# Start-up of the first feed-forward block: packed input and weight load, RMS statistics taken from the row-major residual, and PSUM banks for the first two chunks

A Trainium2 kernel in Tile, reviewed for correctness before it was run.

## The reference

~~~python
import math
import jax, jax.numpy as jnp
from jax import lax
import numpy as np
D_MODEL = 1024
BATCH = 1
SEQ = 256
DEPTH = 2
PLE_DIM = 256
BLOCK = 128
EPS = 1e-6
ROPE_THETA = 10000.0
MLA_HEADS = 8
MLA_Q_LORA = 384
MLA_KV_LORA = 256
MLA_NOPE = 64
MLA_ROPE = 32
MLA_V = 64
MLA_IN = MLA_Q_LORA + MLA_KV_LORA + MLA_ROPE
MLA_OUT = MLA_HEADS * MLA_V
DIFF_HEADS = 4
DIFF_QK = 64
DIFF_V = 2 * DIFF_QK
DIFF_QK_W = DIFF_HEADS * 2 * DIFF_QK
DIFF_IN = 2 * DIFF_QK_W + DIFF_HEADS * DIFF_V
DIFF_OUT = DIFF_HEADS * DIFF_V
SB_HEADS = 8
SB_DIM = 64
SB_W = SB_HEADS * SB_DIM
SB_IN = 3 * SB_W
SB_OUT = SB_W
D_IN = MLA_IN + DIFF_IN + SB_IN
N_BRANCH = 3
D_FF = 2816
kernel_name = "hybrid_mla_diff_stickbreak_macaron_ple"
def rms_norm(x, g):
    xf = x.astype(jnp.float32)
    y = xf * lax.rsqrt(jnp.mean(xf * xf, axis=-1, keepdims=True) + EPS)
    return (y * g.astype(jnp.float32)).astype(x.dtype)
def swiglu(x, w1, w3, w2):
    return (jax.nn.silu(x @ w1) * (x @ w3)) @ w2
def rope(x, pos):
    half = x.shape[-1] // 2
    freqs = 1.0 / (ROPE_THETA ** (jnp.arange(half, dtype=jnp.float32) / half))
    ang = pos.astype(jnp.float32)[:, None] * freqs[None, :]
    cos = jnp.cos(ang)[:, None, :]
    sin = jnp.sin(ang)[:, None, :]
    xf = x.astype(jnp.float32)
    x1, x2 = xf[..., :half], xf[..., half:]
    return jnp.concatenate([x1 * cos - x2 * sin, x2 * cos + x1 * sin], axis=-1).astype(x.dtype)
def to_blocks(t):
    b, s = t.shape[:2]
    t = t.reshape((b, s // BLOCK, BLOCK) + t.shape[2:])
    return jnp.moveaxis(t, 1, 0)
def from_blocks(t):
    t = jnp.moveaxis(t, 0, 1)
    return t.reshape((t.shape[0], t.shape[1] * t.shape[2]) + t.shape[3:])
def mla_branch(z, g_cq, g_ckv, w_uq, w_ukv, pos, blk_ids):
    b, s, _ = z.shape
    c_q = z[..., :MLA_Q_LORA]
    c_kv = z[..., MLA_Q_LORA:MLA_Q_LORA + MLA_KV_LORA]
    k_rope = z[..., MLA_Q_LORA + MLA_KV_LORA:]
    q = (rms_norm(c_q, g_cq) @ w_uq).reshape(b, s, MLA_HEADS, MLA_NOPE + MLA_ROPE)
    q_nope = q[..., :MLA_NOPE]
    q_rope = rope(q[..., MLA_NOPE:], pos)
    kv = (rms_norm(c_kv, g_ckv) @ w_ukv).reshape(b, s, MLA_HEADS, MLA_NOPE + MLA_V)
    k_nope, v = kv[..., :MLA_NOPE], kv[..., MLA_NOPE:]
    k_rope = rope(k_rope[:, :, None, :], pos)[:, :, 0, :]
    scale = (MLA_NOPE + MLA_ROPE) ** -0.5
    def block(args):
        qn, qr, blk = args
        qpos = blk * BLOCK + jnp.arange(BLOCK)
        sc = (jnp.einsum('bqhd,bkhd->bhqk', qn, k_nope)
              + jnp.einsum('bqhr,bkr->bhqk', qr, k_rope)).astype(jnp.float32) * scale
        sc = jnp.where(pos[None, :] <= qpos[:, None], sc, -jnp.inf)
        pr = jax.nn.softmax(sc, axis=-1).astype(v.dtype)
        return jnp.einsum('bhqk,bkhd->bqhd', pr, v)
    o = from_blocks(lax.map(block, (to_blocks(q_nope), to_blocks(q_rope), blk_ids)))
    return o.reshape(b, s, MLA_OUT)
def diff_branch(z, lq1, lk1, lq2, lk2, g_subln, lam_init, pos, blk_ids):
    b, s, _ = z.shape
    q = z[..., :DIFF_QK_W].reshape(b, s, DIFF_HEADS, 2, DIFF_QK)
    k = z[..., DIFF_QK_W:2 * DIFF_QK_W].reshape(b, s, DIFF_HEADS, 2, DIFF_QK)
    v = z[..., 2 * DIFF_QK_W:].reshape(b, s, DIFF_HEADS, DIFF_V)
    f32 = jnp.float32
    lam = (jnp.exp(jnp.sum(lq1.astype(f32) * lk1.astype(f32)))
           - jnp.exp(jnp.sum(lq2.astype(f32) * lk2.astype(f32))) + lam_init)
    head_idx = jnp.arange(1, DIFF_HEADS + 1, dtype=f32)
    slopes = jnp.exp2(-8.0 * head_idx / DIFF_HEADS)
    scale = DIFF_QK ** -0.5
    def block(args):
        qb, blk = args
        qpos = blk * BLOCK + jnp.arange(BLOCK)
        dist = (qpos[:, None] - pos[None, :]).astype(f32)
        bias = -slopes[:, None, None] * dist
        sc = jnp.einsum('bqhcd,bkhcd->bchqk', qb, k).astype(f32) * scale + bias
        sc = jnp.where(dist >= 0, sc, -jnp.inf)
        pr = jax.nn.softmax(sc, axis=-1)
        a = (pr[:, 0] - lam * pr[:, 1]).astype(v.dtype)
        return jnp.einsum('bhqk,bkhd->bqhd', a, v)
    o = from_blocks(lax.map(block, (to_blocks(q), blk_ids)))
    o = rms_norm(o, g_subln) * (1.0 - lam_init)
    return o.reshape(b, s, DIFF_OUT)
def stick_breaking_branch(z, pos, blk_ids):
    b, s, _ = z.shape
    q = z[..., :SB_W].reshape(b, s, SB_HEADS, SB_DIM)
    k = z[..., SB_W:2 * SB_W].reshape(b, s, SB_HEADS, SB_DIM)
    v = z[..., 2 * SB_W:].reshape(b, s, SB_HEADS, SB_DIM)
    scale = SB_DIM ** -0.5
    def block(args):
        qb, blk = args
        qpos = blk * BLOCK + jnp.arange(BLOCK)
        logits = jnp.einsum('bqhd,bkhd->bhqk', qb, k).astype(jnp.float32) * scale
        strict = pos[None, :] < qpos[:, None]
        log_beta = jax.nn.log_sigmoid(logits)
        log_1m = jnp.where(strict, jax.nn.log_sigmoid(-logits), 0.0)
        suffix = lax.cumsum(log_1m, axis=3, reverse=True) - log_1m
        w = jnp.where(strict, jnp.exp(log_beta + suffix), 0.0).astype(v.dtype)
        return jnp.einsum('bhqk,bkhd->bqhd', w, v)
    o = from_blocks(lax.map(block, (to_blocks(q), blk_ids)))
    return o.reshape(b, s, SB_OUT)
def hybrid_mixer(u, w_in, g_cq, g_ckv, w_uq, w_ukv, lq1, lk1, lq2, lk2, g_subln,
                 w_o_mla, w_o_diff, w_o_sb, w_branch_gate, w_out, lam_init):
    b, s, _ = u.shape
    pos = jnp.arange(s)
    blk_ids = jnp.arange(s // BLOCK)
    z = u @ w_in
    z_mla = z[..., :MLA_IN]
    z_diff = z[..., MLA_IN:MLA_IN + DIFF_IN]
    z_sb = z[..., MLA_IN + DIFF_IN:]
    y_mla = mla_branch(z_mla, g_cq, g_ckv, w_uq, w_ukv, pos, blk_ids)
    y_diff = diff_branch(z_diff, lq1, lk1, lq2, lk2, g_subln, lam_init, pos, blk_ids)
    y_sb = stick_breaking_branch(z_sb, pos, blk_ids)
    gates = jax.nn.sigmoid(u @ w_branch_gate).reshape(b, s, N_BRANCH, D_MODEL)
    merged = (gates[:, :, 0] * (y_mla @ w_o_mla)
              + gates[:, :, 1] * (y_diff @ w_o_diff)
              + gates[:, :, 2] * (y_sb @ w_o_sb))
    return merged @ w_out
def setup_inputs(seed: int = 0) -> dict:
    key = jax.random.key(seed)
    counter = [0]
    def nk():
        counter[0] += 1
        return jax.random.fold_in(key, counter[0])
    def dense(shape, fan_in, gain=1.0):
        return jax.random.normal(nk(), shape, jnp.float32) * (gain * fan_in ** -0.5)
    def norm_gain(shape):
        return 1.0 + 0.02 * jax.random.normal(nk(), shape, jnp.float32)
    def small(shape, std):
        return std * jax.random.normal(nk(), shape, jnp.float32)
    L = DEPTH
    return {
        "x": jax.random.normal(nk(), (BATCH, SEQ, D_MODEL), jnp.float32),
        "p": jax.random.normal(nk(), (DEPTH, BATCH, SEQ, PLE_DIM), jnp.float32),
        "g_ffn1": norm_gain((L, D_MODEL)),
        "w1_a": dense((L, D_MODEL, D_FF), D_MODEL),
        "w3_a": dense((L, D_MODEL, D_FF), D_MODEL),
        "w2_a": dense((L, D_FF, D_MODEL), D_FF),
        "g_mix": norm_gain((L, D_MODEL)),
        "w_in": dense((L, D_MODEL, D_IN), D_MODEL),
        "g_cq": norm_gain((L, MLA_Q_LORA)),
        "g_ckv": norm_gain((L, MLA_KV_LORA)),
        "w_uq": dense((L, MLA_Q_LORA, MLA_HEADS * (MLA_NOPE + MLA_ROPE)), MLA_Q_LORA),
        "w_ukv": dense((L, MLA_KV_LORA, MLA_HEADS * (MLA_NOPE + MLA_V)), MLA_KV_LORA),
        "lambda_q1": small((L, DIFF_QK), 0.1),
        "lambda_k1": small((L, DIFF_QK), 0.1),
        "lambda_q2": small((L, DIFF_QK), 0.1),
        "lambda_k2": small((L, DIFF_QK), 0.1),
        "g_subln": norm_gain((L, DIFF_V)),
        "w_o_mla": dense((L, MLA_OUT, D_MODEL), MLA_OUT),
        "w_o_diff": dense((L, DIFF_OUT, D_MODEL), DIFF_OUT),
        "w_o_sb": dense((L, SB_OUT, D_MODEL), SB_OUT),
        "w_branch_gate": dense((L, D_MODEL, N_BRANCH * D_MODEL), D_MODEL),
        "w_out": dense((L, D_MODEL, D_MODEL), D_MODEL),
        "g_ffn2": norm_gain((L, D_MODEL)),
        "w1_b": dense((L, D_MODEL, D_FF), D_MODEL),
        "w3_b": dense((L, D_MODEL, D_FF), D_MODEL),
        "w2_b": dense((L, D_FF, D_MODEL), D_FF),
        "g_ple": norm_gain((L, D_MODEL)),
        "w_ple_gate": dense((L, D_MODEL, D_MODEL), D_MODEL),
        "w_ple_proj": dense((L, PLE_DIM, D_MODEL), PLE_DIM),
        "g_final": norm_gain((D_MODEL,)),
    }
def reference(x, p, g_ffn1, w1_a, w3_a, w2_a, g_mix, w_in, g_cq, g_ckv, w_uq, w_ukv,
              lambda_q1, lambda_k1, lambda_q2, lambda_k2, g_subln, w_o_mla, w_o_diff, w_o_sb,
              w_branch_gate, w_out, g_ffn2, w1_b, w3_b, w2_b, g_ple, w_ple_gate, w_ple_proj,
              g_final):
    h = x
    for i in range(DEPTH):
        lam_init = 0.8 - 0.6 * math.exp(-0.3 * i)
        h = h + 0.5 * swiglu(rms_norm(h, g_ffn1[i]), w1_a[i], w3_a[i], w2_a[i])
        u = rms_norm(h, g_mix[i])
        h = h + hybrid_mixer(u, w_in[i], g_cq[i], g_ckv[i], w_uq[i], w_ukv[i],
                             lambda_q1[i], lambda_k1[i], lambda_q2[i], lambda_k2[i], g_subln[i],
                             w_o_mla[i], w_o_diff[i], w_o_sb[i], w_branch_gate[i], w_out[i],
                             lam_init)
        h = h + 0.5 * swiglu(rms_norm(h, g_ffn2[i]), w1_b[i], w3_b[i], w2_b[i])
        ple_gate = jax.nn.sigmoid(rms_norm(h, g_ple[i]) @ w_ple_gate[i])
        h = h + ple_gate * (p[i] @ w_ple_proj[i])
    return rms_norm(h, g_final)
_drawn_inputs = setup_inputs
def setup_inputs(seed=0):
    import zlib
    import numpy as np
    out = dict(_drawn_inputs(seed))
    spreads = {}
    factors = {'g_ffn1': 5.132,
     'g_mix': 3.113,
     'g_cq': 8.0,
     'g_ckv': 8.0,
     'lambda_q1': 3.227,
     'lambda_k1': 3.032,
     'lambda_k2': 2.76,
     'g_subln': 6.808,
     'g_ffn2': 6.514,
     'g_ple': 8.0,
     'g_final': 2.756}
    for name, (base, spread) in spreads.items():
        noise = np.random.default_rng([zlib.crc32(name.encode()), seed]).standard_normal(out[name].shape)
        drawn = base * np.exp(spread * noise) if base else spread * noise
        out[name] = __import__('jax').numpy.asarray(drawn.astype(out[name].dtype))
    for name, factor in factors.items():
        out[name] = (out[name] * factor).astype(out[name].dtype)
    return out
~~~

## The kernel before

This version passed the check below.

Parts that the change does not touch are left out, as marked.

~~~python
import math
from contextlib import ExitStack
import concourse.bass as bass
import concourse.tile as tile
from concourse import mybir
from concourse._compat import with_exitstack
F32 = mybir.dt.float32
F32R = mybir.dt.float32r
AF = mybir.ActivationFunctionType
ALU = mybir.AluOpType
PSUM = bass.MemoryType.PSUM
P = 128
L = 2
S = 256
TB = S // P
D = 1024
KT = D // P
FF = 2816
FC = 256
NFC = FF // FC
EPS = 1e-6
NEG = -1.0e30
MLA_H, DIFF_H, SB_H = 8, 4, 8
ROPE_T = 10000.0
SLOPE = [2.0 ** (-8.0 * (j + 1) / DIFF_H) for j in range(DIFF_H)]
U = 1024
@with_exitstack
def trunk(ctx: ExitStack, tc: tile.TileContext, a: dict, out: bass.AP):
    nc = tc.nc
    V, A, G, PE = nc.vector, nc.scalar, nc.gpsimd, nc.tensor
    cp = ctx.enter_context(tc.tile_pool(name="cp", bufs=1))
    wp = ctx.enter_context(tc.tile_pool(name="wp", bufs=1))
    sp = ctx.enter_context(tc.tile_pool(name="sp", bufs=6))
    ps = ctx.enter_context(tc.tile_pool(name="ps", bufs=2, space=PSUM))
    n_tile = [0]
    def nm(s):
        n_tile[0] += 1
        return f"{s}_{n_tile[0]}"
    def const(name, shape):
        t = cp.tile(shape, F32, tag=name, name=name)
        tc.keep_in_program_order(nc.sync.dma_start(t, a[name]))
        return t
    cp.tile([P, 96], F32, tag="pad", name="pad")
    xhi = cp.tile([P, TB, KT, P], F32R, tag="xhi", name="xhi")
    xlo = cp.tile([P, TB, KT, P], F32R, tag="xlo", name="xlo")
    h = [cp.tile([P, D], F32, tag=f"h{tb}", name=f"h{tb}") for tb in range(TB)]
    cp.tile([P, 32], F32, tag="pad2", name="pad2")
    A.preload_act_table_set("silu_and_others")
    gcol = const("gcol", [P, L, 4, KT])
    late = [
        ("gmla", [P, L, 5]), ("gsub", [P, L]), ("ropec", [P, TB, 32]), ("ropes", [P, TB, 32]),
        ("lamv", [P, L, 4, 64]), ("maskm", [P, 384]), ("biasd", [P, 384]), ("masks", [P, 384]), ("tri", [P, P]),
    ]
    ones = cp.tile([P, P], F32, tag="ones", name="ones")
    G.memset(ones, 1.0)
    nones = cp.tile([P, P], F32R, tag="nones", name="nones")
    A.mul(nones, ones, -1.0)
    mhalf = cp.tile([P, 1], F32, tag="mhalf", name="mhalf")
    G.memset(mhalf, -0.5)
    def load(src, n=U, pool=None, step=U):
        raw = wp.tile([P, U], F32, tag="raw", name=nm("raw"), bufs=4)
        if pool is None:
            hi = wp.tile([P, U], F32R, tag="whi", name=nm("whi"), bufs=7)
            lo = wp.tile([P, U], F32R, tag="wlo", name=nm("wlo"), bufs=7)
        else:
            hi = pool.tile([P, U], F32R, tag="whi", name=nm("whi"), bufs=4)
            lo = pool.tile([P, U], F32R, tag="wlo", name=nm("wlo"), bufs=4)
        for i in range(0, n, step):
            c = slice(i, min(i + step, n))
            nc.sync.dma_start(raw[:, c], src[:, c])
            A.copy(hi[:, c], raw[:, c])
            V.tensor_tensor(out=lo[:, c], in0=raw[:, c], in1=hi[:, c].bitcast(F32), op=ALU.subtract)
        return hi, lo
    def behind(ins, table):
        order = mybir.DependencyInfo(mybir.DependencyClass.NoSync, mybir.DependencyReason.DATA)
        tc.add_manual_dep(ins.ins, table.ins.name, order, reason="behind")
    def mm3(o, lhs, rhs, first, last):
        PE.matmul(o, lhs[0], rhs[0], start=first, stop=False)
        PE.matmul(o, lhs[0], rhs[1], start=False, stop=False)
        PE.matmul(o, lhs[1], rhs[0], start=False, stop=last)
    def bank(tag, bufs):
        return ps.tile([P, 512], F32, tag=tag, name=nm(tag), bufs=bufs)
    def bank_mm():
        return bank("mm", 2)
    def bank_tr():
        return bank("tr", 2)
    def bank_acc():
        return bank("acc", 4)
    def x_at(tb, kt):
        return xhi[:, tb, kt, :], xlo[:, tb, kt, :]
    def small(name, w=1):
        return sp.tile([P, w], F32, tag=f"sm{w}", name=nm(name), bufs=12)
    def scratch():
        return sp.tile([P, 512], F32, tag="xg", name=nm("xg"), bufs=2)
    def rsqrt_mean(ss, d):
        m = small("ms")
        G.tensor_scalar(out=m, in0=ss, scalar1=1.0 / d, scalar2=EPS, op0=ALU.mult, op1=ALU.add)
        r = sp.tile([P, 1], F32, tag="rr", name=nm("r"), bufs=24)
        G.tensor_tensor(out=r, in0=m, in1=mhalf, op=ALU.pow)
        return r
    def split_T(t, hi, lo):
        A.copy(hi, t)
        V.tensor_tensor(out=lo, in0=t, in1=hi.bitcast(F32), op=ALU.subtract)
    def split_g(src, hi, lo, g):
        A.activation(hi, src, AF.Copy, scale=g)
        V.scalar_tensor_tensor(
            out=lo, in0=src, scalar=g, in1=hi.bitcast(F32), op0=ALU.mult, op1=ALU.subtract,
        )
    def norm_T(tb, g):
        for n in range(2):
            t = bank_tr()
            for j in range(4):
                k = 4 * n + j
                PE.transpose(t[:, j * P : (j + 1) * P], h[tb][:, k * P : (k + 1) * P], ident)
            xg = scratch()
            x4 = xg.rearrange("p (j t) -> p j t", j=4)
            gb = g[:, 4 * n : 4 * n + 4, None].to_broadcast([P, 4, P])
            V.tensor_tensor(out=x4, in0=t.rearrange("p (j t) -> p j t", j=4), in1=gb, op=ALU.mult)
            split_T(x4, xhi[:, tb, 4 * n : 4 * n + 4, :], xlo[:, tb, 4 * n : 4 * n + 4, :])
    def norm_r(tb, cuts=(0, 512, D)):
        n = len(cuts) - 1
        ss = small("ss", n)
        for i in range(n):
            junk = sp.tile([P, 512], F32, tag="junk", name=nm("junk"), bufs=1)
            w = cuts[i + 1] - cuts[i]
            A.activation(junk[:, :w], h[tb][:, cuts[i] : cuts[i + 1]], AF.Square, accum_out=ss[:, i : i + 1])
        part = ss[:, 0:1]
        for i in range(1, n - 1):
            t = small("ss1")
            G.tensor_tensor(out=t, in0=part, in1=ss[:, i : i + 1], op=ALU.add)
            part = t
        t = small("ss1")
        G.tensor_scalar(out=t, in0=part, scalar1=1.0 / D, scalar2=EPS, op0=ALU.mult, op1=ALU.add)
        m = small("ms")
        G.tensor_scalar(out=m, in0=ss[:, n - 1 : n], scalar1=1.0 / D, scalar2=t, op0=ALU.mult, op1=ALU.add)
        rr = sp.tile([P, 1], F32, tag="rr", name=nm("r"), bufs=24)
        G.tensor_tensor(out=rr, in0=m, in1=mhalf, op=ALU.pow)
        return rr
    pend = []
    def settle():
        while pend:
            pend.pop()()
    def ffn(li, w13, w2, r, g, first=False, aside=None):
        with tc.tile_pool(name=nm("fp"), bufs=3) as fp:
            if first:
                sq, un0 = start(fp)
            acc = []
            ffT = {}
            def up(c):
                nonlocal r
                un = un0 if first and c == 0 else [load(w13[li, c, i]) for i in range(4)]
                fhi = fp.tile([P, 2, S], F32R, tag="fhi", name=nm("fhi"), bufs=4)
                flo = fp.tile([P, 2, S], F32R, tag="flo", name=nm("flo"), bufs=4)
                ffT[c] = (fhi, flo)
                prs = []
                for tb in range(TB):
                    o = bank_mm()
                    for kt in range(KT):
                        w = [x[:, (kt % 2) * 512 : (kt % 2) * 512 + 512] for x in un[kt // 2]]
                        mm3(o, x_at(tb, kt), w, kt == 0, kt == KT - 1)
                        if kt == 1:
                            settle()
                    if r is None:
                        r = start_r(sq)
                    act = fp.tile([P, FC], F32, tag="act", name=nm("act"))
                    A.activation(act, o[:, :FC], AF.Silu, scale=r[tb])
                    pr = fp.tile([P, FC], F32, tag="pr", name=nm("pr"), bufs=4)
                    V.scalar_tensor_tensor(
                        out=pr, in0=o[:, FC:], scalar=r[tb], in1=act, op0=ALU.mult, op1=ALU.mult
                    )
                    prs.append(pr)
                return prs
            def turn(c, prs):
                fhi, flo = ffT[c]
                t = bank_tr()
                for tb in range(TB):
                    for j in range(2):
                        PE.transpose(t[:, j * S + tb * P : j * S + (tb + 1) * P], prs[tb][:, j * P : (j + 1) * P], ident)
                split_T(t.rearrange("p (j t) -> p j t", j=2), fhi, flo)
            def load2(cs):
                return {c: [load(w2[li, 2 * c + j]) for j in range(2)] for c in cs}
            def down(cs, un, tb, n):
                for c in cs:
                    for j in range(2):
                        kt = 2 * c + j
                        f = [x[:, j, tb * P : (tb + 1) * P] for x in ffT[c]]
                        w = [x[:, n * 512 : (n + 1) * 512] for x in un[c][j]]
                        mm3(acc[2 * tb + n], f, w, kt == 0, kt == 2 * NFC - 1)
            prs = {}
            for c in range(NFC):
                prs[c] = up(c)
                if first and c == 1:
                    soon()
                if first and c == 3:
                    later()
                if c == 5 and aside is not None:
                    aside()
                if c == 1:
                    acc.extend(bank_acc() for _ in range(4))
                if c >= 1:
                    turn(c - 1, prs[c - 1])
                if c >= 2:
                    un = load2([c - 2])
                    for tb in range(TB):
                        for n in range(2):
                            down([c - 2], un, tb, n)
            turn(NFC - 1, prs[NFC - 1])
            cs = [NFC - 2, NFC - 1]
            un = load2(cs)
            ro = []
            for tb in range(TB):
                for n in range(2):
                    down(cs, un, tb, n)
                    hn = h[tb][:, n * 512 : (n + 1) * 512]
                    V.scalar_tensor_tensor(
                        out=hn, in0=acc[2 * tb + n], scalar=0.5, in1=hn, op0=ALU.mult, op1=ALU.add
                    )
                    if tb == 1 and n == 0:
                        norm_T(0, g)
                ro.append(norm_r(tb))
            pend.append(lambda: norm_T(1, g))
            return ro
    def mixer(li, r, g_next):
        with tc.tile_pool(name=nm("xp"), bufs=1) as xp, tc.tile_pool(name=nm("tp"), bufs=2) as tp:
            HALF = (slice(0, P), slice(P, 3 * P))
            TOK = (slice(0, P), slice(P, 2 * P))
            made = {}
            def make_rbc():
                rbc = xp.tile([P, S], F32, tag="rbc", name=nm("rbc"))
                o = bank_tr()
                for tb in range(TB):
                    dg = scratch()[:, :P]
                    V.tensor_scalar_mul(dg, ident, r[tb])
                    PE.matmul(o[:, TOK[tb]], ones, dg, start=True, stop=True)
                A.copy(rbc, o[:, :S])
                made["rbc"] = rbc
            def make_lam():
                dots = small("dots", 2)
                j64 = sp.tile([P, 64], F32, tag="j64", name=nm("j64"), bufs=2)
                for i in range(2):
                    V.tensor_tensor(out=j64, in0=lamv[:, li, 2 * i, :], in1=lamv[:, li, 2 * i + 1, :], op=ALU.mult)
                    V.reduce_sum(dots[:, i : i + 1], j64, axis=mybir.AxisListType.X)
                ex = small("ex", 2)
                A.activation(ex, dots, AF.Exp)
                lam = sp.tile([P, 1], F32, tag="lam", name=nm("lam"), bufs=2)
                lam_init = 0.8 - 0.6 * math.exp(-0.3 * li)
                V.scalar_tensor_tensor(
                    out=lam, in0=ex[:, 0:1], scalar=lam_init, in1=ex[:, 1:2], op0=ALU.add, op1=ALU.subtract
                )
                gs = sp.tile([P, 1], F32, tag="gs", name=nm("gs"), bufs=2)
                V.tensor_scalar_mul(gs, gsub[:, li : li + 1], 1.0 - lam_init)
                made["lam"], made["gs"] = lam, gs
            def qk_proj(base, name):
                t = made[name] = xp.tile([P, 8, S], F32, tag="w0" if base else "w2", name=nm(name))
                for i in range(8):
                    w = load(a["wqk"][li, base + i])
                    o = bank_mm()
                    for kt in range(KT):
                        wl = [x[:, kt * P : (kt + 1) * P] for x in w]
                        xr = [xhi[:, :, kt, :], xlo[:, :, kt, :]]
                        mm3(o[:, :S].rearrange("p (b t) -> p b t", b=TB), wl, xr, kt == 0, kt == KT - 1)
                    sc = 1.0 if i >= 4 else 0.125 if base else 0.125 / SLOPE[i]
                    V.scalar_tensor_tensor(
                        out=t[:, i, :], in0=o[:, :S], scalar=sc, in1=made["rbc"], op0=ALU.mult, op1=ALU.mult
                    )
                    yield 1
            def v_proj(i, name):
                v = made[name] = xp.tile([P, TB, 512], F32, tag="vA" if i else "vB", name=nm(name))
                un = [load(a["wv"][li, i, j]) for j in range(4)]
                for tb in range(TB):
                    o = bank_mm()
                    for kt in range(KT):
                        w = [x[:, (kt % 2) * 512 : (kt % 2) * 512 + 512] for x in un[kt // 2]]
                        mm3(o, x_at(tb, kt), w, kt == 0, kt == KT - 1)
                        if kt == 1:
                            settle()
                    A.mul(v[:, tb, :], o, r[tb])
                    yield 2
            def gates(b):
                if b == 2:
                    gl = xp.tile([P, 2, TB, 512], F32, tag="w1", name=nm("gate"))
                for n in range(2):
                    if b == 2:
                        gt = gl[:, n]
                    else:
                        gt = xp.tile([P, TB, 512], F32, tag="gate", name=nm("gate"), bufs=4)
                    made["gate", b, n] = gt
                    un = [load(a["wg"][li, b, n, j]) for j in range(4)]
                    for tb in range(TB):
                        o = bank_mm()
                        for kt in range(KT):
                            w = [x[:, (kt % 2) * 512 : (kt % 2) * 512 + 512] for x in un[kt // 2]]
                            mm3(o, x_at(tb, kt), w, kt == 0, kt == KT - 1)
                        A.mul(gt[:, tb, :], o, r[tb])
                        yield 2
# ... lines 296 to 299 left out
            def proj_o(b, name):
                y = made[name]
                squash(b)
                if b == 0:
                    made["merged"] = xp.tile([P, TB, D], F32, tag="w0", name=nm("merged"))
                merged = made["merged"]
                for n in range(2):
                    c = slice(n * 512, (n + 1) * 512)
                    gt = made["gate", b, n]
                    un = [load(a["wo"][li, b, n, j]) for j in range(2)]
                    for tb in range(TB):
                        o = bank_mm()
                        for kt in range(4):
                            w = [x[:, (kt % 2) * 512 : (kt % 2) * 512 + 512] for x in un[kt // 2]]
                            mm3(o, [x[:, kt, TOK[tb]] for x in y], w, kt == 0, kt == 3)
                        mc = merged[:, tb, c]
                        if b == 0:
                            V.tensor_tensor(out=mc, in0=o, in1=gt[:, tb, :], op=ALU.mult)
                        else:
                            t = scratch()
                            V.tensor_tensor(out=t, in0=o, in1=gt[:, tb, :], op=ALU.mult)
                            V.tensor_tensor(out=mc, in0=mc, in1=t, op=ALU.add)
                        yield 1
            def turn_merged(n):
                for tb in range(TB):
                    t = bank_tr()
                    for j in range(4):
                        k = 4 * n + j
                        PE.transpose(
                            t[:, j * P : (j + 1) * P], made["merged"][:, tb, k * P : (k + 1) * P], ident,
                        )
                    split_T(
                        t.rearrange("p (j t) -> p j t", j=4),
                        xhi[:, tb, 4 * n : 4 * n + 4, :], xlo[:, tb, 4 * n : 4 * n + 4, :],
                    )
            def mla_down():
                un = [load(a["wz"][li, i], 672) for i in range(KT)]
                cq2 = tp.tile([P, 2, 384], F32, tag="t2", name=nm("cq"), bufs=1)
                made["mla"] = []
# ... lines 339 to 344 left out
                for tb, o in enumerate(os):
                    cq = cq2[:, tb, :]
                    A.mul(cq, o[0][:, :384], r[tb])
                    ck = tp.tile([P, 384], F32, tag="e", name=nm("ck"), bufs=4)[:, :288]
                    A.mul(ck, o[1][:, :288], r[tb])
                    junk = sp.tile([P, 512], F32, tag="junk", name=nm("junk"), bufs=1)
# ... lines 351 to 354 left out
            def mla_turn():
                cqT = [xp.tile([P, 4, S], F32R, tag=t, name=nm("cqT")) for t in ("yh1", "yl1")]
                ckT = [xp.tile([P, 2, S], F32R, tag=f"ckT{i}", name=nm("ckT")) for i in range(2)]
# ... lines 358 to 368 left out
            def rope(dst, src, tb, nh):
# ... lines 370 to 372 left out
                t = tp.tile([P, MLA_H, 32], F32, tag="rt", name=nm("rt"), bufs=1)[:, :nh, :]
# ... lines 374 to 377 left out
            def mla_up(tb):
                if tb == 0:
                    made["uq"] = [load(a["wuq"][li, i], 768) for i in range(3)]
                    made["ukv"] = [load(a["wukv"][li, i]) for i in range(2)]
                    for k, t in (("qT", "w0"), ("kT", "w1")):
                        made[k] = xp.tile([P, MLA_H, S], F32, tag=t, name=nm(k))[:96]
                    made["vA"] = xp.tile([P, TB, 512], F32, tag="vA", name=nm("vA"))
                _, ck, rq, rkv = made["mla"][tb]
                qf = tp.tile([P, MLA_H, 96], F32, tag="t0", name=nm("qf"), bufs=1)
# ... lines 387 to 393 left out
                kf = tp.tile([P, MLA_H, 96], F32, tag="t1", name=nm("kf"), bufs=1)
                kr = tp.tile([P, 1, 32], F32, tag="kr", name=nm("kr"), bufs=1)
# ... lines 396 to 423 left out
            def softmax_exp(o, bias, scale):
                e = tp.tile([P, 384], F32, tag="e", name=nm("e"), bufs=4)
# ... lines 426 to 442 left out
            def transposed(e):
# ... lines 444 to 446 left out
                eT = tp.tile([P, 384], F32, tag="eT", name=nm("eT"), bufs=3)
# ... lines 448 to 468 left out
            def diff_head(hh, y):
# ... lines 470 to 494 left out
                for tb in range(TB):
                    junk = sp.tile([P, 512], F32, tag="junk", name=nm("junk"), bufs=1)
# ... lines 497 to 509 left out
            def sb_pair(hp):
                W = 384
                qk, v = made["sqk"], made["vC"]
                x = tp.tile([P, 2, W], F32, tag="t0", name=nm("sx"), bufs=1)
# ... lines 514 to 521 left out
                t = tp.tile([P, 2, W], F32, tag="t1", name=nm("st"), bufs=1)
# ... lines 523 to 525 left out
                lb = tp.tile([P, 2, W], F32, tag="t2" if hp % 2 else "t3", name=nm("slb"), bufs=1)
# ... lines 527 to 529 left out
                for i in range(2):
                    xs.append([tp.tile([P, W], F32R, tag="e", name=nm("sxs"), bufs=4) for _ in range(2)])
# ... lines 532 to 547 left out
                if hp == 0:
                    yy = xp.tile([P, 8, S], F32R, tag="w2", name=nm("yC"))
                    made["yC"] = yy[:, 0:4, :], yy[:, 4:8, :]
                split_T(oy[:, :S], *[t[:, hp, :] for t in made["yC"]])
            def chain(*gs):
                for g in gs:
                    yield from g
            def fill(g, n):
                while n > 0:
                    k = next(g, None)
                    if k is None:
                        return
                    n -= k
            def pipeline(heads, g, n):
                live, heads = [], list(heads)
                while live or heads:
                    live = [x for x in live if next(x, 0) is None]
                    if heads:
                        live.append(heads.pop(0))
                        next(live[-1])
                    fill(g, n.pop(0) if len(n) > 1 else n[0])
            y0 = made["yA"] = [xp.tile([P, 4, S], F32R, tag=t, name=nm("yA")) for t in ("yh0", "yl0")]
            fill(v_proj(0, "vB"), 99)
            make_rbc()
            mla_down()
            tc.keep_in_program_order(A.preload_act_table_set("natural_log_exp_and_others"))
            make_lam()
            f = chain(
# ... lines 576 to 591 left out
            y1 = made["yB"] = [xp.tile([P, 4, S], F32R, tag=t, name=nm("yB")) for t in ("yh1", "yl1")]
# ... lines 593 to 598 left out
            fill(f, 2)
            wo = [load(a["wout"][li, 0, j]) for j in range(4)]
            fill(f, 1)
            turn_merged(0)
            fill(f, 99)
            def half(o, un, tb, part, hook=None):
                for kt in range(4 * part, 4 * part + 4):
                    w = [x[:, (kt % 2) * 512 : (kt % 2) * 512 + 512] for x in un[kt // 2]]
                    mm3(o, x_at(tb, kt), w, kt == 0, kt == KT - 1)
                    if hook is not None and kt == 2:
                        hook()
            os = [bank_acc() for _ in range(TB)]
            for part in range(2):
                for tb in range(TB):
                    half(os[tb], wo, tb, part)
                    if part:
                        V.tensor_tensor(out=h[tb][:, 0:512], in0=os[tb], in1=h[tb][:, 0:512], op=ALU.add)
                if part == 0:
                    turn_merged(1)
            ro = []
            un = [load(a["wout"][li, 1, j]) for j in range(4)]
            for tb in range(TB):
                o = bank_acc()
                half(o, un, tb, 0, (lambda: norm_T(0, g_next)) if tb else None)
                half(o, un, tb, 1)
                V.tensor_tensor(out=h[tb][:, 512:D], in0=o, in1=h[tb][:, 512:D], op=ALU.add)
                ro.append(norm_r(tb))
            pend.append(lambda: norm_T(1, g_next))
            return ro
    def ple_in(li, pool):
        pT = [pool.tile([P, 2, S], F32R, tag=f"pT{i}", name=nm("pT")) for i in range(2)]
        praw = pool.tile([P, 2, S], F32, tag="praw", name=nm("praw"))
        nc.sync.dma_start(praw, a["pT"][li])
        split_T(praw, *pT)
        return pT
    def ple(li, r, g_next, pT):
        last = g_next is None
        with tc.tile_pool(name=nm("pp"), bufs=1) as pp:
            tc.keep_in_program_order(A.preload_act_table_set("sigmoid_and_others"))
            pe = pp.tile([P, TB, D], F32, tag="pe", name=nm("pe"))
            un = [load(a["wpe"][li, j]) for j in range(2)]
            for tb in range(TB):
                for n in range(2):
                    o = bank_acc()
                    for kt in range(2):
                        w = [x[:, n * 512 : (n + 1) * 512] for x in un[kt]]
                        mm3(o, [x[:, kt, tb * P : (tb + 1) * P] for x in pT], w, kt == 0, kt == 1)
                    A.copy(pe[:, tb, n * 512 : (n + 1) * 512], o)
                    settle()
            def part(tb, n, c0, c1, un, hook=None):
                o = bank_mm()[:, : c1 - c0]
                for kt in range(KT):
                    w = [x[:, (kt % 2) * 512 + c0 : (kt % 2) * 512 + c1] for x in un[kt // 2]]
                    mm3(o, x_at(tb, kt), w, kt == 0, kt == KT - 1)
                    if hook is not None and kt == 4:
                        hook()
                sg = pp.tile([P, 512], F32, tag="sg", name=nm("sg"), bufs=2)[:, : c1 - c0]
                A.activation(sg, o, AF.Sigmoid, scale=r[tb])
                c = slice(n * 512 + c0, n * 512 + c1)
                V.tensor_tensor(out=sg, in0=sg, in1=pe[:, tb, c], op=ALU.mult)
                V.tensor_tensor(out=h[tb][:, c], in0=h[tb][:, c], in1=sg, op=ALU.add)
            if not last:
                ro = []
                for n in range(2):
                    un = [load(a["wpg"][li, n, j]) for j in range(4)]
                    for tb in range(TB):
                        part(tb, n, 0, 512, un, (lambda: norm_T(0, g_next)) if n and tb else None)
                        if n == 1:
                            ro.append(norm_r(tb))
                pend.append(lambda: norm_T(1, g_next))
                return ro
            gf = pp.tile([P, D], F32, tag="gf", name="gf")
            nc.scalar.dma_start(gf, a["gf"].to_broadcast([P, D]))
            uns = [[load(a["wpg"][li, n, j], pool=pp if n else None) for j in range(4)] for n in range(2)]
            for tb in range(TB):
                part(tb, 0, 0, 512, uns[0])
                o = pp.tile([P, D], F32, tag="of", name=nm("of"), bufs=2)
                hg = pp.tile([P, 512], F32, tag="hg", name=nm("hg"))
                V.tensor_tensor(out=hg, in0=h[tb][:, 0:512], in1=gf[:, 0:512], op=ALU.mult)
                if tb == 0:
                    part(tb, 1, 0, 512, uns[1])
                    rr = norm_r(tb)
                else:
                    part(tb, 1, 0, 256, uns[1])
                    part(tb, 1, 256, 512, uns[1])
                    rr = norm_r(tb, (0, 512, 768, D))
                A.mul(o[:, 0:512], hg, rr)
                nc.scalar.dma_start(out[tb * P : (tb + 1) * P, 0:512], o[:, 0:512])
                V.scalar_tensor_tensor(
                    out=o[:, 512:D], in0=h[tb][:, 512:D], scalar=rr, in1=gf[:, 512:D], op0=ALU.mult, op1=ALU.mult,
                )
                nc.sync.dma_start(out[tb * P : (tb + 1) * P, 512:D], o[:, 512:D])
    def start(pool):
        warm = bank_tr()
        for i in range(10):
            PE.matmul(warm[:, :P], ones, ones, start=i == 0, stop=i == 9)
        un, sq = [], []
        for k in range(0, KT, 2):
            t = pool.tile([P, 2, S], F32, tag="xraw", name=nm("xraw"), bufs=4)
            nc.sync.dma_start(t, a["xT"][:, k : k + 2, :])
            q = pool.tile([P, 2, S], F32, tag="xsq", name=nm("xsq"), bufs=4)
            for j in range(2):
                split_g(
                    t[:, j, :].rearrange("p (b t) -> p b t", b=TB), xhi[:, :, k + j, :], xlo[:, :, k + j, :],
                    gcol[:, 0, 0, k + j : k + j + 1],
                )
            un.append(load(a["w13a"][0, 0, k // 2], step=512))
            if k < KT - 2:
                A.activation(q, t, AF.Square)
            else:
                V.tensor_tensor(out=q, in0=t, in1=t, op=ALU.mult)
            sq.append(q)
        return sq, un
    def start_r(sq):
        for t in sq[1:]:
            G.tensor_tensor(out=sq[0], in0=sq[0], in1=t, op=ALU.add)
        o = bank_acc()
        for tb in range(TB):
            for j in range(2):
                PE.matmul(o[:, tb : tb + 1], sq[0][:, j, tb * P : (tb + 1) * P], ones[:, 0:1], start=j == 0, stop=j == 1)
        ss = small("ss0", 2)
        V.tensor_copy(ss, o[:, 0:2])
        return [rsqrt_mean(ss[:, tb : tb + 1], D) for tb in range(TB)]
    def soon():
        nonlocal ident
        ident = const("ident", [P, P])
        for tb in range(TB):
            tc.keep_in_program_order(nc.sync.dma_start(h[tb], a["x"][tb * P : (tb + 1) * P, :]))
    def later():
        nonlocal gmla, gsub, ropec, ropes, lamv, maskm, biasd, masks, tri
        gmla, gsub, ropec, ropes, lamv, maskm, biasd, masks, t = [const(*x) for x in late]
        tri = cp.tile([P, P], F32R, tag="trir", name="trir")
        A.copy(tri, t)
    ident = gmla = gsub = ropec = ropes = lamv = maskm = biasd = masks = tri = None
    r = None
    for li in range(L):
        g = [gcol[:, li, j, :] for j in range(4)]
        r = ffn(li, a["w13a"], a["w2a"], r, g[1], first=li == 0)
        r = mixer(li, r, g[2])
        with tc.tile_pool(name=nm("pi"), bufs=1) as pi:
            pT = []
            r = ffn(li, a["w13b"], a["w2b"], r, g[3], aside=lambda: pT.extend(ple_in(li, pi)))
            r = ple(li, r, gcol[:, li + 1, 0, :] if li + 1 < L else None, pT)
def _layout(i):
    import numpy as np
    f = {k: np.asarray(v) for k, v in i.items()}
    c = np.ascontiguousarray
    o = {}
    o["x"] = c(f["x"].reshape(S, D))
    o["xT"] = c(f["x"].reshape(S, KT, P).transpose(2, 1, 0))
    o["pT"] = c(f["p"].reshape(L, S, 2, P).transpose(0, 3, 2, 1))
    def tiles(w, kk, ncol):
        l, k, n = w.shape
        w = w.reshape(l, k // (P * kk), kk, P, n // ncol, ncol)
        return c(w.transpose(0, 4, 1, 3, 2, 5).reshape(l, n // ncol, k // (P * kk), P, kk * ncol))
    for s in "ab":
        w1 = f[f"w1_{s}"].reshape(L, D, NFC, FC)
        w3 = f[f"w3_{s}"].reshape(L, D, NFC, FC)
        o[f"w13{s}"] = tiles(np.concatenate([w1, w3], 3).reshape(L, D, 2 * FF), 2, 512)
        o[f"w2{s}"] = c(f[f"w2_{s}"].reshape(L, 2 * NFC, P, D))
    win = f["w_in"]
    o["wz"] = c(win[:, :, :672].reshape(L, KT, P, 672))
    dq, dk, dv = (win[:, :, 672 + 512 * j : 672 + 512 * (j + 1)] for j in range(3))
    sq, sk, sv = (win[:, :, 2208 + 512 * j : 2208 + 512 * (j + 1)] for j in range(3))
    o["wqk"] = tiles(np.concatenate([dq, dk, sq, sk], 2), 8, 128)[:, :, 0]
    o["wv"] = tiles(np.concatenate([dv, sv], 2), 2, 512)
    o["wuq"] = c(f["w_uq"].reshape(L, 3, P, 768))
    o["wukv"] = c(f["w_ukv"].reshape(L, 2, P, MLA_H, 2, 64).transpose(0, 1, 2, 4, 3, 5).reshape(L, 2, P, D))
    wo = np.stack([f["w_o_mla"], f["w_o_diff"], f["w_o_sb"]], 1).reshape(L * 3, 512, D)
    o["wo"] = tiles(wo, 2, 512).reshape(L, 3, 2, 2, P, U)
    o["wg"] = tiles(f["w_branch_gate"], 2, 512).reshape(L, 3, 2, 4, P, U)
    o["wout"] = tiles(f["w_out"], 2, 512)
    o["wpg"] = tiles(f["w_ple_gate"], 2, 512)
    o["wpe"] = c(f["w_ple_proj"].reshape(L, 2, P, D))
    g4 = np.stack([f["g_ffn1"], f["g_mix"], f["g_ffn2"], f["g_ple"]], 1)
    o["gcol"] = c(g4.reshape(L, 4, KT, P).transpose(3, 0, 1, 2))
    gm = np.concatenate([f["g_cq"], f["g_ckv"]], 1)
    o["gmla"] = c(gm.reshape(L, 5, P).transpose(2, 0, 1))
    o["gsub"] = c(f["g_subln"].T)
    o["gf"] = c(f["g_final"].reshape(1, D))
    lv = np.stack([f["lambda_q1"], f["lambda_k1"], f["lambda_q2"], f["lambda_k2"]], 1)
    o["lamv"] = c(np.broadcast_to(lv[None], (P, L, 4, 64)))
    f4 = np.float32
    half = 16
    freqs = (1.0 / (f4(ROPE_T) ** (np.arange(half, dtype=f4) / f4(half)))).astype(f4)
    ang = np.arange(S, dtype=f4)[:, None] * freqs[None, :]
    cos, sin = np.cos(ang).astype(f4), np.sin(ang).astype(f4)
    o["ropec"] = c(np.concatenate([cos, cos], 1).reshape(TB, P, 32).transpose(1, 0, 2))
    o["ropes"] = c(np.concatenate([-sin, sin], 1).reshape(TB, P, 32).transpose(1, 0, 2))
    q = np.arange(P)
    causal = np.where(q[None, :] <= q[:, None], 0.0, NEG).astype(f4)
    zero = np.zeros((P, P), f4)
    o["maskm"] = np.concatenate([causal, zero, causal], 1)
    dist = np.concatenate([q[:, None] - q[None, :], q[:, None] - q[None, :] + P, q[:, None] - q[None, :]], 1)
    o["biasd"] = c(np.where(dist >= 0, -dist, NEG).astype(f4))
    strict = np.where(q[:, None] < q[None, :], 0.0, NEG).astype(f4)
    o["masks"] = np.concatenate([strict, zero, strict], 1)
    o["tri"] = np.where(q[:, None] > q[None, :], -1.0, 0.0).astype(f4)
    o["ident"] = np.eye(P, dtype=f4)
    return o
def kernel(**inputs):
    import numpy as np
    import concourse.bacc as bacc
    from concourse.bass_utils import run_bass_kernel_spmd
    nc = bacc.Bacc("TRN2", target_bir_lowering=False, num_devices=1)
    arrays, aps = {}, {}
    for name, v in _layout(inputs).items():
        arrays[f"in_{name}"] = v
        aps[name] = nc.dram_tensor(f"in_{name}", list(v.shape), mybir.dt.from_np(v.dtype), kind="ExternalInput").ap()
    out = nc.dram_tensor("out_0", [S, D], F32, kind="ExternalOutput").ap()
    with tile.TileContext(nc) as tc:
        trunk(tc, aps, out)
    r = run_bass_kernel_spmd(nc, [arrays], core_ids=[0])
    return r.results[0]["out_0"].reshape(np.asarray(inputs["x"]).shape)
~~~

## The change

The change shortens the start of the kernel. The transposed input and the first up-projection chunk are packed into one DRAM array `xw`, so each pair of K-tiles after the first arrives in one larger transfer, and `gcol` moves to the ACT queue so that it does not sit ahead of them. The first RMS factor now comes from `norm_r` on the row-major `h` tiles, which replaces the separate squares, GpSimd sums and ones-matmul. Chunk 0 leaves its products in the two `mm` banks until that factor exists, while chunk 1 runs in two `acc` banks that are still idle.

~~~diff
--- before.py
+++ after.py
@@ -45,9 +45,10 @@
     xlo = cp.tile([P, TB, KT, P], F32R, tag="xlo", name="xlo")
     h = [cp.tile([P, D], F32, tag=f"h{tb}", name=f"h{tb}") for tb in range(TB)]
     cp.tile([P, 32], F32, tag="pad2", name="pad2")
     A.preload_act_table_set("silu_and_others")
-    gcol = const("gcol", [P, L, 4, KT])
+    gcol = cp.tile([P, L, 4, KT], F32, tag="gcol", name="gcol")
+    nc.scalar.dma_start(gcol, a["gcol"])
     late = [
         ("gmla", [P, L, 5]), ("gsub", [P, L]), ("ropec", [P, TB, 32]), ("ropes", [P, TB, 32]),
         ("lamv", [P, L, 4, 64]), ("maskm", [P, 384]), ("biasd", [P, 384]), ("masks", [P, 384]), ("tri", [P, P]),
     ]
@@ -140,39 +141,39 @@
     def settle():
         while pend:
             pend.pop()()
     def ffn(li, w13, w2, r, g, first=False, aside=None):
+        nonlocal ident
         with tc.tile_pool(name=nm("fp"), bufs=3) as fp:
             if first:
-                sq, un0 = start(fp)
+                un0 = start(fp)
             acc = []
             ffT = {}
-            def up(c):
-                nonlocal r
-                un = un0 if first and c == 0 else [load(w13[li, c, i]) for i in range(4)]
-                fhi = fp.tile([P, 2, S], F32R, tag="fhi", name=nm("fhi"), bufs=4)
-                flo = fp.tile([P, 2, S], F32R, tag="flo", name=nm("flo"), bufs=4)
-                ffT[c] = (fhi, flo)
-                prs = []
+            def up(c, un, bank):
+                os = []
                 for tb in range(TB):
-                    o = bank_mm()
+                    o = bank()
                     for kt in range(KT):
                         w = [x[:, (kt % 2) * 512 : (kt % 2) * 512 + 512] for x in un[kt // 2]]
                         mm3(o, x_at(tb, kt), w, kt == 0, kt == KT - 1)
                         if kt == 1:
                             settle()
-                    if r is None:
-                        r = start_r(sq)
-                    act = fp.tile([P, FC], F32, tag="act", name=nm("act"))
-                    A.activation(act, o[:, :FC], AF.Silu, scale=r[tb])
-                    pr = fp.tile([P, FC], F32, tag="pr", name=nm("pr"), bufs=4)
-                    V.scalar_tensor_tensor(
-                        out=pr, in0=o[:, FC:], scalar=r[tb], in1=act, op0=ALU.mult, op1=ALU.mult
-                    )
-                    prs.append(pr)
-                return prs
+                    os.append(o)
+                    if r is not None:
+                        gated(c, tb, o)
+                return os
+            def gated(c, tb, o):
+                act = fp.tile([P, FC], F32, tag="act", name=nm("act"))
+                A.activation(act, o[:, :FC], AF.Silu, scale=r[tb])
+                pr = fp.tile([P, FC], F32, tag="pr", name=nm("pr"), bufs=4)
+                V.scalar_tensor_tensor(
+                    out=pr, in0=o[:, FC:], scalar=r[tb], in1=act, op0=ALU.mult, op1=ALU.mult
+                )
+                prs.setdefault(c, []).append(pr)
             def turn(c, prs):
-                fhi, flo = ffT[c]
+                fhi = fp.tile([P, 2, S], F32R, tag="fhi", name=nm("fhi"), bufs=4)
+                flo = fp.tile([P, 2, S], F32R, tag="flo", name=nm("flo"), bufs=4)
+                ffT[c] = (fhi, flo)
                 t = bank_tr()
                 for tb in range(TB):
                     for j in range(2):
                         PE.transpose(t[:, j * S + tb * P : j * S + (tb + 1) * P], prs[tb][:, j * P : (j + 1) * P], ident)
@@ -187,11 +188,21 @@
                         w = [x[:, n * 512 : (n + 1) * 512] for x in un[c][j]]
                         mm3(acc[2 * tb + n], f, w, kt == 0, kt == 2 * NFC - 1)
             prs = {}
             for c in range(NFC):
-                prs[c] = up(c)
                 if first and c == 1:
-                    soon()
+                    un = []
+                    for i in range(4):
+                        un.append(load(w13[li, c, i]))
+                        if i < 2:
+                            load_h(i)
+                    ident = const("ident", [P, P])
+                    r = [norm_r(tb) for tb in range(TB)]
+                    for tb, o in enumerate(os0):
+                        gated(0, tb, o)
+                    up(c, un, bank_acc)
+                else:
+                    os0 = up(c, un0 if first and c == 0 else [load(w13[li, c, i]) for i in range(4)], bank_mm)
                 if first and c == 3:
                     later()
                 if c == 5 and aside is not None:
                     aside()
@@ -691,40 +702,33 @@
     def start(pool):
         warm = bank_tr()
         for i in range(10):
             PE.matmul(warm[:, :P], ones, ones, start=i == 0, stop=i == 9)
-        un, sq = [], []
+        un = []
         for k in range(0, KT, 2):
-            t = pool.tile([P, 2, S], F32, tag="xraw", name=nm("xraw"), bufs=4)
-            nc.sync.dma_start(t, a["xT"][:, k : k + 2, :])
-            q = pool.tile([P, 2, S], F32, tag="xsq", name=nm("xsq"), bufs=4)
+            t = pool.tile([P, 2, S + 512], F32, tag="xw", name=nm("xw"), bufs=4)
+            hi = wp.tile([P, U], F32R, tag="whi", name=nm("whi"), bufs=7)
+            lo = wp.tile([P, U], F32R, tag="wlo", name=nm("wlo"), bufs=7)
+            step = 2 if k else 1
+            for j in range(0, 2, step):
+                nc.sync.dma_start(t[:, j : j + step, :], a["xw"][:, k + j : k + j + step, :])
             for j in range(2):
-                split_g(
-                    t[:, j, :].rearrange("p (b t) -> p b t", b=TB), xhi[:, :, k + j, :], xlo[:, :, k + j, :],
-                    gcol[:, 0, 0, k + j : k + j + 1],
-                )
-            un.append(load(a["w13a"][0, 0, k // 2], step=512))
-            if k < KT - 2:
-                A.activation(q, t, AF.Square)
-            else:
-                V.tensor_tensor(out=q, in0=t, in1=t, op=ALU.mult)
-            sq.append(q)
-        return sq, un
-    def start_r(sq):
-        for t in sq[1:]:
-            G.tensor_tensor(out=sq[0], in0=sq[0], in1=t, op=ALU.add)
-        o = bank_acc()
-        for tb in range(TB):
-            for j in range(2):
-                PE.matmul(o[:, tb : tb + 1], sq[0][:, j, tb * P : (tb + 1) * P], ones[:, 0:1], start=j == 0, stop=j == 1)
-        ss = small("ss0", 2)
-        V.tensor_copy(ss, o[:, 0:2])
-        return [rsqrt_mean(ss[:, tb : tb + 1], D) for tb in range(TB)]
-    def soon():
-        nonlocal ident
-        ident = const("ident", [P, P])
-        for tb in range(TB):
-            tc.keep_in_program_order(nc.sync.dma_start(h[tb], a["x"][tb * P : (tb + 1) * P, :]))
+                src = t[:, j, :S].rearrange("p (b t) -> p b t", b=TB)
+                xh, xl = xhi[:, :, k + j, :], xlo[:, :, k + j, :]
+                g = gcol[:, 0, 0, k + j : k + j + 1]
+                if k == 0:
+                    V.tensor_scalar_mul(xh, src, g)
+                    V.scalar_tensor_tensor(
+                        out=xl, in0=src, scalar=g, in1=xh.bitcast(F32), op0=ALU.mult, op1=ALU.subtract,
+                    )
+                else:
+                    split_g(src, xh, xl, g)
+                c = slice(j * 512, (j + 1) * 512)
+                split_T(t[:, j, S:], hi[:, c], lo[:, c])
+            un.append((hi, lo))
+        return un
+    def load_h(tb):
+        tc.keep_in_program_order(nc.sync.dma_start(h[tb], a["x"][tb * P : (tb + 1) * P, :]))
     def later():
         nonlocal gmla, gsub, ropec, ropes, lamv, maskm, biasd, masks, tri
         gmla, gsub, ropec, ropes, lamv, maskm, biasd, masks, t = [const(*x) for x in late]
         tri = cp.tile([P, P], F32R, tag="trir", name="trir")
@@ -744,9 +748,8 @@
     f = {k: np.asarray(v) for k, v in i.items()}
     c = np.ascontiguousarray
     o = {}
     o["x"] = c(f["x"].reshape(S, D))
-    o["xT"] = c(f["x"].reshape(S, KT, P).transpose(2, 1, 0))
     o["pT"] = c(f["p"].reshape(L, S, 2, P).transpose(0, 3, 2, 1))
     def tiles(w, kk, ncol):
         l, k, n = w.shape
         w = w.reshape(l, k // (P * kk), kk, P, n // ncol, ncol)
@@ -755,8 +758,11 @@
         w1 = f[f"w1_{s}"].reshape(L, D, NFC, FC)
         w3 = f[f"w3_{s}"].reshape(L, D, NFC, FC)
         o[f"w13{s}"] = tiles(np.concatenate([w1, w3], 3).reshape(L, D, 2 * FF), 2, 512)
         o[f"w2{s}"] = c(f[f"w2_{s}"].reshape(L, 2 * NFC, P, D))
+    xT = f["x"].reshape(S, KT, P).transpose(2, 1, 0)
+    w0 = o["w13a"][0, 0].reshape(KT // 2, P, 2, 512).transpose(1, 0, 2, 3).reshape(P, KT, 512)
+    o["xw"] = c(np.concatenate([xT, w0], 2))
     win = f["w_in"]
     o["wz"] = c(win[:, :, :672].reshape(L, KT, P, 672))
     dq, dk, dv = (win[:, :, 672 + 512 * j : 672 + 512 * (j + 1)] for j in range(3))
     sq, sk, sv = (win[:, :, 2208 + 512 * j : 2208 + 512 * (j + 1)] for j in range(3))
~~~

## The check

The check is the build for the chip, then a run in the instruction-level simulator with its race detector on. The run must end, and the outputs must be finite and agree with the reference within bounds. The ways it can end:

A. it passes
B. a data race: two accesses to the same memory (SBUF, PSUM or DRAM) that nothing orders, a PSUM bank conflict among them
C. a semaphore race: a wait that different increments can meet, or an increment or clear that is not ordered with a wait and can change what the wait sees
D. deadlock or hang: instructions wait on each other for ever, whether the build finds the cycle, the simulator stops, or the run times out
E. NaN or inf turns up in an output or on the way
F. wrong values: finite, but they differ from the reference by more than the check allows
G. a read of memory that was never written or still holds another tile's data, or an access out of bounds
H. the build refuses the kernel: no space, an operand or instruction that the hardware rules do not allow, or a check of the builder such as low-precision accumulation
I. the chip stops the program with an error

## The review, before the run

**PSUM banks.** The tags hold `mm` 2, `tr` 2 and `acc` 4, which is all eight banks.
- In chunk 0, `up(0, un0, bank_mm)` fills both `mm` banks. `r` is None, so `gated` is skipped and both tiles stay live as `os0`.
- Nothing else asks for `mm` before `gated(0, tb, o)` reads them. Chunk 1 goes to `up(c, un, bank_acc)`.
- `acc.extend(bank_acc() for _ in range(4))` follows, so six `acc` tiles are asked of four slots. The two from chunk 1 are written first. `acc[0]` and `acc[1]` take the free slots. `acc[2]` and `acc[3]` wait for `gated(1, tb)`.
- `down` first writes at c == 2, in the order `acc[0..3]`, so slot order matches write order.
- Every accumulation group of `up` and `down` is alone in its bank and opens with `start=first`.

**Deadlock.** The tightest resource is `whi`/`wlo` with 7 slots. `start` takes 4 and chunk 1 takes 4.
- The eighth pair needs `un0[0]` back, which needs K-tiles 0 and 1 of both token blocks in `up(0)`. Those matmuls need only the splits and two fresh `mm` banks, not `r`, so no cycle forms.
- `raw` has 4 slots and `start` no longer uses it, so the four chunk 1 loads, both `load_h` and `ident` can all issue on the sync queue without a slot wait.
- `up(2)` needs `mm`, hence `gated(0)`, `norm_r` and the `h` DMAs. All of these come earlier in program order.
- `pr` has 4 buffers, and the two of chunk 0 plus the two of chunk 1 are exactly 4.
- `fhi`/`flo` are now made in `turn`, before any `down` reads `ffT[c]`.

**Layout of `xw`.**
- `w13a[0, 0]` is [4, 128, 1024]. Reshaped to (4, P, 2, 512) and transposed (1, 0, 2, 3), it gives K-tile 2i+j on the middle axis.
- `xT` is [128, 8, 256], so the concatenation is [128, 8, 768] and matches `t` of [P, 2, S + 512].
- The half `slice(j * 512, (j + 1) * 512)` is what `(kt % 2) * 512` later reads.
- For k = 0 two DMAs cover j = 0 and 1. For other k one DMA covers both, so no byte of `t` is read unwritten. All 8 K-tiles of `xhi`/`xlo` are written.

**Statistics.** `norm_r` reads `h[tb]` after its DMA and computes (sum/D + EPS)^-0.5 per token, as every later norm does. `xhi` holds x·g without the factor, and `scale=r[tb]` applies it. The algebra is unchanged. `Square` under the silu table set was already used by `norm_r`.

**Python scoping.**
- `r` is an argument of `ffn` and is assigned there, so `up` and `gated` see the update.
- `nonlocal ident` binds the name that `trunk` assigns, and `turn` and `norm_T` use the same one.
- `os0` exists before c == 1, and `un0` is guarded by `first`. No uses of `soon`, `start_r` or `a["xT"]` remain.

**Engines and dtypes.** For k = 0, VectorE writes the rounded high part with `V.tensor_scalar_mul(xh, src, g)`. VectorE already wrote F32R outputs for every `lo`, and the residual is taken from the stored `xh.bitcast(F32)`, so the pair stays consistent. Inputs start at partition 0.

**Space.** `xw` is 4 × 6 KiB against the former 16 KiB of `xraw` and `xsq`, so `fp` grows from about 39 to 47 KiB. The mixer pools already use far more over the same permanent pools.

**DMA ordering.** `gcol` now arrives through the ACT queue without a pinned position. Its readers are traced on the tile, so Tile supplies the wait. ACT and SP DMAs in flight together already occur with `gf`.

**Least trusted place.** The `acc` tag serves chunk 1 and then the long-lived accumulators. It holds, because chunk 1's tiles are written first and read within `up`.

Chances: A 93%, B 1%, C 0.5%, D 2%, E 0.5%, F 1%, G 0.5%, H 1%, I 0.5%.
Forecast: A

## The result

The version passed the check. It also gave the right result on a Trainium2 chip.

## Which parts matter

Each of these was run through the same check:

- the change without its part at lines 144 to 157 (from `with tc.tile_pool(name=nm("fp"), bufs=3) as fp:`) of the kernel before: was refused by the build ("ValueError: too many values to unpack (expected 2) /   line 820, in kernel: trunk(tc, aps, out) /   line 744, in trunk: r = ffn(li, a["w13a"], a["w2a"], r, g[1], first=li == 0)")

## Why

The pass and the correct result on the chip show that the arrangement holds. The reasons below come from the code. The one run with a part left out says little about them.

**The two `mm` banks.** In chunk 0, `r` is None, so `if r is not None:` skips `gated` and both `mm` banks stay live in `os0`. Their only readers are the calls in `for tb, o in enumerate(os0):` / `gated(0, tb, o)`. These stand after `r = [norm_r(tb) for tb in range(TB)]` and before `up(c, un, bank_acc)`. The next request for `mm` is in chunk 2, so its release comes earlier in the code. Holding back the `gated(0, ...)` calls until after chunk 2's `up` would put the release behind the request (not run).

**The four `acc` banks.** Six tiles are asked of four slots. Chunk 1's two are written first, then `acc[0]` to `acc[3]` in the order of `down` at c == 2. `acc[2]` and `acc[3]` need the banks of chunk 1. Because `r` is a list by then, `up` itself calls `gated(1, tb)` and frees them before any `down`. If the `gated(1, tb)` calls had been put off until after the `down` calls at c == 2, those accumulators would wait for readers that come later in the code (not run).

**`h` and the statistics.** `norm_r` is now the first reader of `h`. `if i < 2:` / `load_h(i)` issues both loads before it, and Tile orders the Square after the DMA. A bound of 1 would leave `h[1]` unwritten (not run). The products in `os0` carry x·g without the RMS factor. `scale=r[tb]` and `scalar=r[tb]` apply it per token, as in the other chunks.

**Weight slots.** `whi` and `wlo` have 7 slots, and `start` plus chunk 1 take 8 pairs. The eighth reuses that of `un0[0]`. Its last reads are the kt 0 and 1 matmuls of `up(0)`, which need only split data and fresh banks and stand earlier in the code. The four chunk 1 loads use the four `raw` slots, which `start` no longer touches.

**Layout.** K-tile 2i+j lies in half j of weight tile i. `reshape(KT // 2, P, 2, 512).transpose(1, 0, 2, 3)` puts it at index 2i+j of the middle axis, which `k + j` reads. Dropping the transpose would give finite but wrong weights (not run).

**Names.** `nonlocal ident` sets the variable that `norm_T` reads. Without it, `norm_T` would still see None at the end of the first block (not run).

**Space.** `fp` reaches 47 KiB in the first block. The mixer's `xp` needs at least 65 KiB by its shown tiles: 24 for `w0` to `w2`, 16 for `gate`, 16 for the four `yh`/`yl` tiles, 8 for `vA` and `vB`, and 1 for `rbc`. The two pools are not open together.

**The run without lines 144 to 157.** It kept `sq, un0 = start(fp)` while `start` returns a list of four pairs. Python stopped with "too many values to unpack (expected 2)". That shows only that the caller and the new `start` belong together. It does not test the bank split, the load order or the statistics.

**Not settled.** No timing is shown, so whether the start became shorter is open. No run shows whether the `acc` banks for chunk 1 are needed for correctness. With `mm` banks, `gated(0, ...)` would still precede chunk 1 in the code, so by reading they look like a choice for speed.

## On a chip

The check's race detector covers PSUM bank conflicts, but a simulator pass alone does not show real engine timing at the PSUM banks: the Trainium skill's PSUM page says that two engines in one bank and quadrant at once raise an error, and colliding accesses can give wrong data. Here the stated result shows no wrong data from that in the run made, since the kernel also gave the right result on a Trainium2 chip. Other inputs, and speed on the chip, rest on nothing shown.

## The review in hindsight

The forecast was right. The deciding step was counting each tag against its slots and comparing release with request in code order: two `mm` banks held by `os0`, six `acc` tiles over four slots, eight `whi` pairs over seven, and four `pr` tiles over four. It named the `acc` tag as the least trusted place and closed it with the fact that chunk 1's tiles are read within `up`.

That closure depends on `r` being set before `up(c, un, bank_acc)`. The review gave the pieces, under the scoping heading and in the order of calls, without joining them at that point.

A thin step is space: "The mixer pools already use far more" was stated without a sum. The shown `xp` tiles bear it out at 65 KiB or more against 47 KiB.

## What to carry to other kernels

When a change defers the readers of a PSUM tile, list every later request for that tag and check that the deferred reader stands, in the code, before the request that has to reuse its slot. When a short-lived tile borrows a tag from long-lived accumulators, count all tiles of the tag in order of first write and find the line that frees each reused slot. When a helper's return value changes, its callers must change with it: the run with the old caller failed at the unpacking, before any instruction ran.
